# A change to a kernel

A Trainium2 kernel in raw Bass. Each change is traced through the code before it is run; then its result is given, and at the end why.

## The inputs

From the reference program:

~~~python
D_MODEL = 1024
BATCH = 1
SEQ = 256
DEPTH = 1
CHUNK = 64
Q_BLOCK = 128
SB_HEADS = 8
SB_HEAD_DIM = 64
SB_WIDTH = SB_HEADS * SB_HEAD_DIM
RW_HEADS = 8
RW_HEAD_DIM = 64
RW_WIDTH = RW_HEADS * RW_HEAD_DIM
W_LORA = 64
A_LORA = 64
G_LORA = 128
GN_EPS = RW_HEAD_DIM * 1e-5
N_BRANCH = 2
SB_COLS = 3 * SB_WIDTH
RW_COLS = 3 * RW_WIDTH + W_LORA + A_LORA + G_LORA
GATE_COLS = N_BRANCH * D_MODEL
IN_COLS = SB_COLS + RW_COLS + GATE_COLS
D_FF = ((8 * D_MODEL + 3 * 256 - 1) // (3 * 256)) * 256
RMS_EPS = 1e-6
D_MIX = D_MODEL
POOL_WIDTH = D_MIX // 4
POOL_WINDOWS = (2, 4, 8, 16)
N_POOL_GROUPS = len(POOL_WINDOWS)
POOL_GROUP_DIM = POOL_WIDTH // N_POOL_GROUPS
SSD_WIDTH = D_MIX - POOL_WIDTH
SSD_HEAD_DIM = 64
SSD_HEADS = SSD_WIDTH // SSD_HEAD_DIM
SSD_GROUPS = 4
SSD_HEADS_PER_GROUP = SSD_HEADS // SSD_GROUPS
SSD_STATE = 128
SSD_CONV = 4
SSD_CHUNK = 128
SSD_CONV_DIM = SSD_WIDTH + 2 * SSD_GROUPS * SSD_STATE
N_EXPERT_GROUPS = 4
EXPERTS_PER_GROUP = 8
TOP_K = 2
def setup_inputs(seed=0):
    out = dict(first_inputs(seed))
    for name, value in second_inputs(seed + 1).items():
        if name != "x":
            out[name + "_2"] = value
    return out
def setup_inputs(seed=0):
    import zlib
    import numpy as np
    out = dict(_drawn_inputs(seed))
    spreads = {}
    factors = {'lnx_b': 3.911, 'conv_b_2': 3.17, 'b_group_2': 8.0, 'b_router_2': 4.998, 'd_skip_2': 3.068}
    for name, (base, spread) in spreads.items():
        noise = np.random.default_rng([zlib.crc32(name.encode()), seed]).standard_normal(out[name].shape)
        drawn = base * np.exp(spread * noise) if base else spread * noise
        out[name] = __import__('jax').numpy.asarray(drawn.astype(out[name].dtype))
    for name, factor in factors.items():
        out[name] = (out[name] * factor).astype(out[name].dtype)
    return out
~~~

## The kernel

This version passes the check below. Parts that the changes do not touch are left out, as marked.

~~~python
import numpy as np
import concourse.bass as bass
from concourse import mybir
from contextlib import ExitStack
F32 = mybir.dt.float32
F32R = mybir.dt.float32r
U8 = mybir.dt.uint8
I32 = mybir.dt.int32
ALU = mybir.AluOpType
ACT = mybir.ActivationFunctionType
AX = mybir.AxisListType
P = 128
SEQ = 256
NT = SEQ // P
D = 1024
KD = D // P
HEADS = 8
DH = 64
WID = HEADS * DH
PAIRS = HEADS // 2
CH = 64
# ... lines 22 to 24 left out
KF = FF // P
# ... lines 26 to 36 left out
EXPERTS = 32
EG = 4
# ... lines 39 to 43 left out
CAP = 64
RING = 3
# ... lines 46 to 55 stand in the diff
        at += w
    return out, at
CONST, NCONST = const_layout()
def host_constants():
    c = np.zeros((P, NCONST), np.float32)
    i, j = np.arange(P)[:, None], np.arange(P)[None, :]
    same = (i // CH) == (j // CH)
    def put(name, v):
        a, b = CONST[name]
        c[:, a:b] = v
    put("ident", i == j)
    put("ones", 1.0)
# ... lines 68 to 74 stand in the diff
    a, b = CONST["head_sum"]
    s = np.zeros((P, PAIRS, HEADS), np.float32)
    t = np.zeros((P, PAIRS, P), np.float32)
# ... lines 78 to 86 left out
    put("thirty_second", 1.0 / 32)
    put("rev_group", np.tile(EG - np.arange(EG), NT)[None, :])
    put("rev_expert", np.tile(EXPERTS - np.arange(EXPERTS), NT)[None, :])
# ... lines 90 to 102 stand in the diff
    out = np.zeros((P, GRP, SEQ + P), np.float32)
    for g, w in enumerate(WINDOWS):
        band = ((s <= t) & (s > t - w)) / np.minimum(t + 1, w) - (s == t)
# ... lines 106 to 114 left out
def par_columns():
    out, block, at = {}, [], 0
# ... lines 117 to 123 left out
def ada_banks(turn):
    return ([("as", ADA_EARLY[turn - 1])] if turn else []) + ([("ad", ADA_EARLY[turn])] if turn < len(ADA_EARLY) else [])
def plan_banks():
    o = [("par", 0)] + [("hT", 0, kk) for kk in range(4)]
    for mm in RW_ORDER:
# ... lines 129 to 133 left out
    o += [("z", h) for h in range(HEADS)] + [("v", i) for i in range(NT)]
    o += [("tok", 0, a) for a in range(4)]
    for mm in range(2):
# ... lines 137 to 161 stand in the diff
    o += [("mg", dm) for dm in range(KD)]
    o += [("mo", i, n) for n in range(2) for i in range(NT)]
# ... lines 164 to 184 left out
ADA_EARLY = (0, 1, 2, 3, 4, 5, 10, 11)
# ... lines 186 to 188 left out
QTOK = 4 * SEQ
NORM1, RW, PROJ, PREP, TOKENS, WKV, GATES, MERGE, POST1, FFN, DOWN, PROJ2, CONV, SCAN, MIXED, MOE = range(16)
# ... lines 191 to 197 stand in the diff
    ("kT", QTOK, RW, TOKENS), ("vT", QTOK, RW, TOKENS), ("b", QTOK, PROJ, TOKENS),
# ... lines 199 to 209 stand in the diff
    ("fT", KF * SEQ, FFN, DOWN), ("fh", KF * SEQ, FFN, DOWN), *[(f"hrw{n}", SLOT, RW, (PROJ, PROJ, RW)[n]) for n in range(3)],
    ("hh0", KD * SEQ, RW, PROJ), ("hl0", KD * SEQ, RW, PROJ),
    *[(f"hi{n}", SLOT, GATES, PROJ2) for n in range(3)],
# ... lines 213 to 231 left out
PLACED = {
# ... lines 233 to 240 left out
    "oneT": 17472, "gate": 17728, "lg": 17792, "dif": 17920, "xn3": 17920, "gup": 18432, "kh": 18432,
    "gates3": 18432, "acs": 18432, "ea": 18480, "da": 18512, "dtmp": 18544, "dt": 18576, "parrow": 18944, "u": 18944,
    "vp": 19456, "hh0": 19456, "hi2": 19456, "ew2_5": 19968, "a": 21504, "btok": 21504, "ew2_0": 22016, "bh": 22528,
# ... lines 244 to 250 stand in the diff
    at = {name: (PLACED[name], PLACED[name] + w) for name, w, _, _ in BUFFERS}
    for a, _, first, last in BUFFERS:
# ... lines 253 to 258 left out
def build(nc, A, out):
    BANK = plan_banks()
    ctx = ExitStack()
    with ctx:
        sems = {}
        def S(name):
            if name not in sems:
                sems[name] = ctx.enter_context(nc.semaphore(name))
            return sems[name]
        start = {}
        def sb(name, shape, dt=F32):
            start[name] = -(-nc.sbuf_base // 32) * 32
            return ctx.enter_context(nc.sbuf_tensor(name, shape, dt))
# ... lines 272 to 278 stand in the diff
        small = sb("small", [P, 616])
        crowded = sb("crowded", [P, 1], I32)
# ... lines 281 to 284 left out
        bank = [ctx.enter_context(nc.psum_tensor(f"bank{b}", [P, 512], F32)) for b in range(8)]
        bank_full = [S(f"bank_full{b}") for b in range(8)]
        bank_free = [S(f"bank_free{b}") for b in range(8)]
        def K(name):
            a, b = CONST[name]
            return con[:, a:b]
# ... lines 291 to 298 stand in the diff
            assert at[0] <= 616
            return small[:, at[0] - w:at[0]]
        ss, ms, sd, rstd = ([tiny(4) for _ in range(7)] for _ in range(4))
        omu, total, pc, modc = tiny(14), tiny(16), tiny(16), tiny(48)
# ... lines 303 to 305 left out
        def B(name, *dims):
            a, b = where[name]
            ap = arena[:, a:b]
            if len(dims) == 1:
                return ap.rearrange("p (a b) -> p a b", a=dims[0])
            if len(dims) == 2:
                return ap.rearrange("p (a b c) -> p a b c", a=dims[0], b=dims[1])
            if len(dims) == 3:
                return ap.rearrange("p (a b c d) -> p a b c d", a=dims[0], b=dims[1], c=dims[2])
            return ap
        junk, first_junk, parrow, cb = B("junk"), B("first_junk"), B("parrow", NPAR), B("cb", KD)
        g1, g2, wua, gup, npost, fpost, fin = (B(n) for n in ("g1", "g2", "wua", "gup", "npost", "fpost", "fin"))
        xn = [B(f"xn{n}", NT) for n in range(4)]
        osb, gT, bon, tmp, bh, kh, kT, vT, bT = (B(n, 4) for n in ("osb", "gT", "bon", "tmp", "bh", "kh", "kT", "vT", "b"))
# ... lines 320 to 322 left out
        kr = B("kr", PAIRS, NT, 2)
        az, rz = B("az", HEADS), B("rz", HEADS)
        vp, zb = B("vp", NT, HEADS), B("zb", NT, HEADS)
# ... lines 326 to 332 stand in the diff
        mo, dno, fT, sil = B("mo", NT), B("dno", NT), B("fT", KF), B("sil", 2)
        hi, hi_rw = ([rounded(f"{b}_high{n}", [SLOT], "arena", where[f"{b}{n}"][0]) for n in range(3)] for b in ("hi", "hrw"))
# ... lines 335 to 354 left out
        one, oneT = rounded("one_r", [NT, 2 * P], "arena", where["one"][0]), rounded("one_turned", [SEQ], "arena", where["oneT"][0])
# ... lines 356 to 361 left out
        def write(pe, key):
            b, turn = BANK[key]
            if turn:
                pe.wait_ge(bank_free[b], turn)
            return bank[b]
        def full(key):
            return bank_full[BANK[key][0]], 1
        def filled(eng, key):
            b, turn = BANK[key]
            eng.wait_ge(bank_full[b], turn + 1)
            return bank[b]
        def free(key):
            return bank_free[BANK[key][0]], 1
        def drained(eng, key):
            b, turn = BANK[key]
            eng.wait_ge(bank_free[b], turn + 1)
# ... lines 378 to 386 left out
        for c, last in enumerate((("qk", 1), ("qk", 3), ("v", 1))):
# ... lines 388 to 420 left out
        for n, (key, parts, last) in enumerate(W):
# ... lines 422 to 567 left out
        def _(pe):
# ... lines 569 to 723 left out
            def ada_sum(c):
                drained(pe, ("ad", c))
                ps = write(pe, ("as", c))
                if c in SPREAD_CHUNKS:
                    o = 64 * (c % 2)
                    for k in range(KD):
                        last = mm(ps[o:o + 64, k:k + 1], modp[c][:, 64 * k:64 * k + 64], K("thirty_second")[:, 0:1],
                                  start=True, stop=True)
                elif c in COLUMN_CHUNKS:
                    for j in range(4):
                        last = mm(ps[:, j:j + 1], modp[c][:, j * P:(j + 1) * P], K("thirty_second")[:, 0:1],
                                  start=True, stop=True)
                else:
                    last = mm(ps[:, 0:512], K("thirty_second"), modp[c], start=True, stop=True)
                last.then_inc(*full(("as", c)))
            def ada(turn):
                if turn:
                    ada_sum(ADA_EARLY[turn - 1])
                if turn < len(ADA_EARLY):
                    ada_chunk(ADA_EARLY[turn])
# ... lines 744 to 767 left out
            for j in range(2):
                gate_ps = write(pe, ("ga", j))
                for h in range(4 * j, 4 * j + 4):
# ... lines 771 to 782 left out
                    mm(ps[:, SEQ:SEQ + P], K("neg_suffix"), rz[:, h, SEQ:SEQ + P], start=False, stop=True,
                       skip_group_check=True).then_inc(*full(("l", h)))
# ... lines 785 to 787 left out
            for p in range(PAIRS):
# ... lines 789 to 792 left out
                for h in range(2):
                    d = DH * h
                    n = 2 * p + h
                    mm(ps[d:d + DH, 0:SEQ], vtok[:, 0, n * DH:(n + 1) * DH], az[:, n, 0:SEQ], start=True, stop=False,
                       skip_group_check=True)
                    last = mm(ps[d:d + DH, P:SEQ], vtok[:, 1, n * DH:(n + 1) * DH], az[:, n, SEQ:SEQ + P],
                              start=False, stop=True, skip_group_check=True)
# ... lines 800 to 912 stand in the diff
                    last = mm(ps[:, h * SEQ:(h + 1) * SEQ], K("head_mean"), yT[:, 2 * j + h, :], start=True, stop=True)
# ... lines 914 to 926 left out
            def branch_out(dm, half):
                ps = write(pe, ("mg", dm)) if half == 0 else bank[BANK["mg", dm][0]]
                wkey, src = (("sb_out", (osb_hi, osb_lo)), ("rw_out", (orw_hi, orw_lo)))[half]
# ... lines 930 to 1310 left out
        def _(act):
# ... lines 1312 to 1436 left out
            def to_tokens(i):
                ps = filled(act, ("tok", i, 0))
                A_(zb[:, i, :, DH:P], ps[:, :].rearrange("p (h d) -> p h d", h=HEADS), ACT.Copy).then_inc(*free(("tok", i, 0)))
                ps = filled(act, ("tok", i, 1))
                A_(btok[:, i, :], ps[:, :], ACT.Copy).then_inc(*free(("tok", i, 1)))
# ... lines 1442 to 1451 left out
            def ada_rows(c):
                ps = filled(act, ("ad", c))
                dst, src = modp[c], ps[:, :]
                if c in SPREAD_CHUNKS:
                    dst, src = dst.rearrange("p (k q) -> p q k", k=KD), src.rearrange("p (q k) -> p q k", k=KD)
                A_(dst, src, ACT.Copy).then_inc(*free(("ad", c)))
            for p in range(PAIRS):
                if p == 2:
# ... lines 1460 to 1490 stand in the diff
            A_(hT_hi[3][:, :, :], hT[:, :, :], ACT.Copy).then_inc(S("h3_high"), 1)
# ... lines 1492 to 1495 left out
            A_(osb_hi[:, :, :], osb, ACT.Copy).then_inc(S("osb_high"), 1)
# ... lines 1497 to 1499 left out
            A_(nmr[0:HEADS, :], nmr[0:HEADS, :], ACT.Sqrt).then_inc(S("y_sd"), 1)
# ... lines 1501 to 1505 left out
            act.wait_ge(S("orw"), 1)
            A_(orw_hi[:, :, :], orw, ACT.Copy).then_inc(S("orw_high"), 1)
# ... lines 1508 to 1510 left out
            for dm in range(KD):
                act.wait_ge(S("merged"), dm + 1)
                A_(merged_hi[:, dm, :], gates[dm], ACT.Copy).then_inc(S("merged_high"), 1)
# ... lines 1514 to 1707 left out
            with act.Else():
                with act.Fori(0, EP) as it:
                    for x in range(2):
                        for i in range(NT):
                            act.wait_ge(S("hidden"), it * 8 + (4 * x + 2 * i + 2))
                            A_(sa[:, i, :], bank[4 + 2 * i][:, :], ACT.Silu).then_inc(S("sa"), 1)
                        for i in range(NT):
                            act.wait_ge(S("turns"), it * 4 + (2 * x + i + 1))
                            A_(acT[:, i, :, :], bank[4 + 2 * i][:, :].rearrange("p (f t) -> p f t", f=KE), ACT.Copy
                               ).then_inc(S("turned"), 1)
# ... lines 1718 to 1727 left out
            act.dma_start(out_tok[:, 1, 512:D], xres[:, 1, 512:D]).then_inc(S("stored"), 16)
        @block.gpsimd
        def _(pool):
            pool.wait_ge(S("csil"), 1)
            nc.gpsimd.tensor_copy(cb, csil.unsqueeze(2).to_broadcast([P, KD, 32])).then_inc(S("cb"), 1)
            strict = K("strict").unsqueeze(1).unsqueeze(1).to_broadcast([P, 4, 2, P])
# ... lines 1734 to 1736 left out
            for half in range(2):
                pool.wait_ge(S("att_ln"), half + 1)
                hs = slice(4 * half, 4 * half + 4)
                nc.gpsimd.tensor_tensor(rz[:, hs, :], rz[:, hs, :], az[:, hs, :], ALU.add).then_inc(S("att_sum"), 1)
                pool.wait_ge(S("att_sum"), half + 1)
                nc.gpsimd.tensor_tensor(diagonal(rz, half), diagonal(rz, half), strict, ALU.mult).then_inc(S("att_sp"), 1)
# ... lines 1743 to 1754 stand in the diff
            for c in range(KF // 2):
# ... lines 1756 to 1759 left out
        def _(dve):
# ... lines 1761 to 1766 left out
            def cast(ap, *shape):
                return ap.to_broadcast(list(shape))
            sq_seen = [0]
            def inverse_root(n, halves):
                sq_seen[0] += NT * halves
                dve.wait_ge(S("sq"), sq_seen[0])
                src = ss[n][:, 0:NT]
                if halves == 2:
                    v = ss[n].rearrange("p (i h) -> p i h", h=2)
                    link(V.tensor_tensor(ms[n][:, 0:NT], v[:, :, 0], v[:, :, 1], ALU.add))
                    src = ms[n][:, 0:NT]
                V.tensor_scalar(ms[n][:, 0:NT], src, 1.0 / D, EPS, ALU.mult, ALU.add).then_inc(S("ms"), 1)
                dve.wait_ge(S("sd"), WHOLE_NORM[n])
                link(V.reciprocal(rstd[n][:, 0:NT], sd[n][:, 0:NT]))
            def pre_norm(n, s, spread=False):
                inverse_root(n, 1)
                for i in range(NT):
                    dst, src = xn[s][:, i, :], xres[:, i, :]
                    if spread:
                        dst, src = dst.rearrange("t (k p) -> t k p", k=KD), src.rearrange("t (p k) -> t k p", k=KD)
# ... lines 1787 to 1872 left out
                    link(V.tensor_copy(lvl[:, :], B("lvlf")))
# ... lines 1874 to 1913 left out
            V.tensor_tensor(kr[:, :, :, 1, :], by_tile(rT), by_tile(aT), ALU.mult).then_inc(S("kr_r"), 1)
            dve.wait_ge(S("e_exc"), 1)
            V.scalar_tensor_tensor(kr[:, :, :, 0, :], by_tile(kkT), -1.0, by_tile(lw), ALU.mult, ALU.mult).then_inc(S("kr_k"), 1)
            dve.wait_ge(S("e_inv"), 1)
            V.tensor_tensor(bh, bT, tmp, ALU.mult)
            V.tensor_tensor(kh, kT, tmp, ALU.mult).then_inc(S("bk_hat"), 1)
            V.tensor_tensor(ch, cast(tot.unsqueeze(3), P, 4, 4, CH), ch, ALU.subtract).then_inc(S("to_end"), 1)
            dve.wait_ge(S("e_suf"), 1)
            V.tensor_tensor(bT, bT, cum, ALU.mult)
            V.tensor_tensor(kT, kT, cum, ALU.mult).then_inc(S("bk_bar"), 1)
# ... lines 1924 to 1937 left out
            def to_tokens(i):
# ... lines 1939 to 1946 stand in the diff
                V.tensor_scalar(az[:, h, :], ps[:, 0:384], 0.0, None, ALU.min).then_inc(*free(("l", h)))
# ... lines 1948 to 1954 stand in the diff
                    o, k0 = 64 * (c % 2), 8 * (c // 2)
                    V.tensor_tensor(modc[o:o + 64, k0:k0 + KD], ps[o:o + 64, 0:KD], b_perm[o:o + 64, k0 - 24:k0 - 24 + KD],
                                    ALU.add).then_inc(*free(("as", c)))
                elif c in COLUMN_CHUNKS:
                    V.tensor_tensor(modc[:, 4 * c:4 * c + 4], ps[:, 0:4], par("b_ada_2", 4 * c, 4), ALU.add).then_inc(*free(("as", c)))
                else:
                    g = (g1 if c < 6 else g2)[:, 512 * (c % 2):512 * (c % 2) + 512]
# ... lines 1962 to 2015 stand in the diff
                                ps[:, :].rearrange("p (a b) -> p a b", a=2), ALU.subtract).then_inc(*free(("m", j)))
# ... lines 2017 to 2023 left out
            V.tensor_scalar(nmr[0:HEADS, :], ps[0:HEADS, 0:SEQ], 1.0 / DH, GN_EPS, ALU.mult, ALU.add).then_inc(*free(("vn",)))
            dve.wait_ge(S("y_sd"), 1)
            V.reciprocal(nmr[0:HEADS, :], nmr[0:HEADS, :]).then_inc(S("y_inv"), 1)
# ... lines 2027 to 2040 left out
            V.tensor_tensor(orw, yT, gT, ALU.mult).then_inc(S("orw"), 1)
            dve.wait_ge(S("orw_high"), 1)
            V.tensor_tensor(orw_lo[:, :, :], orw, orw_hi[:, :, :].bitcast(F32), ALU.subtract).then_inc(S("orw_low"), 1)
# ... lines 2044 to 2324 left out
            V.tensor_tensor(one_flat, slot, of_quad(posq, 0), ALU.is_equal).then_inc(S("one"), 1)
# ... lines 2326 to 2348 left out
                    V.tensor_tensor(one_flat, slot, of_quad(posq, t), ALU.is_equal).then_inc(S("one"), 1)
# ... lines 2350 to 2458 left out
~~~

## The check

Each version is built for the chip and then run in the instruction-level simulator with its race detector on. The run must end, and the outputs must be finite and agree with the reference within bounds. A version can fail by a data race, a semaphore race, a deadlock, NaN or inf, wrong values, a read of memory that it has not written, or a refusal by the build. The simulator fills memory that was never written with NaN and refuses most reads of bytes that still belong to an earlier tile.

## Change 1, to the kernel above

~~~diff
--- before.py
+++ after.py
@@ -46,10 +46,10 @@
 LEVELS = 6
 NPAR = 3
 def const_layout():
-    names = [("ident", P), ("ones", P), ("neg_suffix", P), ("neg_ones", P), ("strict", P), ("gram_mask", 4 * P),
+    names = [("ident", P), ("ones", P), ("neg_suffix", P), ("neg_ones", P), ("strict", P), ("gram_mask", 4 * CH),
              ("head_block", P), ("head_mean", P), ("scan_reset", SEQ), ("head_sum", PAIRS * HEADS),
              ("head_spread", PAIRS * P), ("causal", P), ("after", P), ("thirty_second", P),
-             ("rev_group", NT * EG), ("rev_expert", NT * EXPERTS), ("slot", CAP)]
+             ("rev_group", NT * EG), ("rev_expert", NT * EXPERTS), ("slot", CAP), ("eye", CH)]
     at, out = 0, {}
     for n, w in names:
         out[n] = (at, at + w)
@@ -68,7 +68,9 @@
     put("neg_suffix", -1.0 * (i >= j))
     put("neg_ones", -1.0)
     put("strict", i < j)
-    put("gram_mask", np.concatenate([same & (i < j), same & (i <= j)] * 2, axis=1))
+    r, t = i % CH, np.arange(CH)[None, :]
+    put("gram_mask", np.concatenate([r < t, r <= t] * 2, axis=1))
+    put("eye", r == t)
     put("head_block", same)
     put("head_mean", same / DH)
     put("scan_reset", (np.arange(SEQ) % CH != 0)[None, :])
@@ -90,13 +92,13 @@
     put("slot", 1.0 + np.arange(CAP)[None, :])
     return c
 def host_level_masks():
-    i, j = np.arange(P)[:, None], np.arange(P)[None, :]
-    m = np.zeros((P, 2, LEVELS, P), np.float32)
+    i, j = np.arange(CH)[:, None], np.arange(CH)[None, :]
+    m = np.zeros((P // CH, CH, 2, LEVELS, CH), np.float32)
     for n in range(LEVELS):
         s = 1 << n
         low = (i // (2 * s) == j // (2 * s)) & ((i // s) % 2 == 1) & ((j // s) % 2 == 0)
-        m[:, 0, n] = low
-        m[:, 1, n] = low.T
+        m[:, :, 0, n] = low
+        m[:, :, 1, n] = low.T
     return m.reshape(P, -1)
 def host_bands():
     t, s = np.arange(SEQ)[None, :], np.arange(SEQ)[:, None]
@@ -137,25 +139,18 @@
         o += [("ga", mm)] + [("l", h) for h in range(4 * mm, 4 * mm + 4)]
     o += [("tok", 1, a) for a in range(4)]
     o += [("o", 0), ("o", 1)] + ada_banks(0) + [("o", 2), ("o", 3)]
-    ada = 1
-    for i in range(NT):
-        o += [("g", i, h) for h in range(HEADS)]
-        o += [("n", i, q) for q in range(2)]
-        for lv in range(1, LEVELS):
-            o += [("x", i, lv, q) for q in range(2)]
-            if lv % 2:
-                o += ada_banks(ada)
-                ada += 1
-            for q in range(2):
-                o += ([("d", i, lv, q)] if lv < LEVELS - 1 else []) + [("dt", i, lv, q)]
-        o += [("w1", i, q) for q in range(2)]
-        o += ada_banks(ada)
-        ada += 1
-        o += [("u", i, q) for q in range(2)]
-        if i == 0:
-            o += [("ry", 0), ("psi", 0), ("psi", 1), ("phi", 1), ("y", 0), ("s", 1)]
-        else:
-            o += [("ry", 1), ("psi", 2), ("phi", 2), ("s", 2), ("y", 1)]
+    both = [(i, q) for i in range(NT) for q in range(2)]
+    o += [("g", i, q, e) for i, q in both for e in range(2)] + ada_banks(1)
+    o += [("n", i, q) for i, q in both]
+    for lv in range(1, LEVELS):
+        o += [("x", i, lv, q) for i, q in both] + ada_banks(lv + 1)
+        for i, q in both:
+            o += ([("d", i, lv, q)] if lv < LEVELS - 1 else []) + [("dt", i, lv, q)]
+    o += [("w1", i, q) for i, q in both] + ada_banks(LEVELS + 1)
+    o += [("u", i, q) for i, q in both] + ada_banks(LEVELS + 2)
+    o += [("ry", 0, c) for c in range(2)] + [("psi", 0), ("psi", 1), ("phi", 1)]
+    o += [("ry", 1, c) for c in range(2)] + [("psi", 2), ("phi", 2)]
+    o += [("y", 0, 0), ("y", 0, 1), ("s", 1), ("y", 1, 0), ("y", 1, 1), ("s", 2)]
     o += [("m", mm) for mm in range(2)]
     o += [("ga", mm) for mm in range(2, 5)] + [("vn",)]
     o += [("ga", mm) for mm in range(5, 7)] + [("vb", mm) for mm in range(2)] + [("ga", 7)]
@@ -191,7 +186,7 @@
 BUFFERS = [
     ("junk", D, MERGE, MIXED), ("first_junk", D, NORM1, NORM1), ("parrow", NPAR * P, NORM1, RW), ("g1", D, PREP, MIXED), ("g2", D, PREP, MOE),
     ("wua", WID, NORM1, RW), ("gup", WID, NORM1, RW), ("cb", KD * 32, NORM1, MIXED), ("npost", D, MERGE, POST1),
-    ("xn0", NT * D, NORM1, NORM1), ("lvlf", 2 * LEVELS * P, NORM1, RW),
+    ("xn0", NT * D, NORM1, NORM1), ("lvlf", 2 * LEVELS * CH, NORM1, RW),
     ("osb", QTOK, TOKENS, MERGE), ("gT", QTOK, RW, GATES), ("bon", QTOK, PROJ, GATES),
     ("tmp", QTOK, RW, GATES), ("nmr", SEQ, RW, GATES),
     ("kr", 2 * QTOK, PROJ, WKV), ("bh", QTOK, PROJ, WKV), ("kh", QTOK, PROJ, WKV),
@@ -199,11 +194,11 @@
     ("rT", QTOK, RW, PROJ), ("lora", 2 * SEQ, RW, RW), ("a", QTOK, RW, PROJ), ("lw", QTOK, RW, PROJ),
     ("kk", QTOK, RW, PROJ), ("cum", QTOK, RW, PROJ), ("qk", 2 * QTOK, PROJ, TOKENS), ("v", NT * WID, PREP, TOKENS),
     ("az", HEADS * 384, PREP, TOKENS), ("rz", HEADS * 384, PREP, TOKENS),
-    ("vp", NT * HEADS * P, TOKENS, WKV), ("btok", NT * WID, TOKENS, WKV), ("ktok", NT * WID, TOKENS, WKV),
+    ("vp", NT * HEADS * DH, TOKENS, WKV), ("btok", NT * WID, TOKENS, WKV), ("ktok", NT * WID, TOKENS, WKV),
     ("zb", NT * HEADS * P, TOKENS, WKV),
-    ("modp", 2 * 512, TOKENS, GATES), ("gm", HEADS * 4 * P, WKV, WKV), ("dd", HEADS * P, WKV, WKV),
-    ("ddT", HEADS * P, WKV, WKV), ("xx", HEADS * P, WKV, WKV), ("up", HEADS * DH, WKV, WKV),
-    ("tk", HEADS * DH, WKV, WKV), ("phi", 2 * PAIRS * P, WKV, WKV), ("psi", 3 * PAIRS * P, WKV, WKV),
+    ("modp", 2 * 512, TOKENS, GATES), ("gm", NT * HEADS * 4 * CH, WKV, WKV), ("dd", NT * HEADS * CH, WKV, WKV),
+    ("ddT", NT * HEADS * CH, WKV, WKV), ("xx", NT * HEADS * CH, WKV, WKV), ("up", NT * HEADS * DH, WKV, WKV),
+    ("tk", NT * HEADS * DH, WKV, WKV), ("phi", 2 * PAIRS * DH, WKV, WKV), ("psi", 3 * PAIRS * DH, WKV, WKV),
     ("ry", QTOK, WKV, WKV), ("y", QTOK, WKV, GATES),
     ("orw", QTOK, GATES, MERGE), ("gates0", 4 * SEQ, TOKENS, POST1), *[(f"gates{n}", 4 * SEQ, GATES, POST1) for n in range(1, 4)],
     ("mo", NT * D, POST1, POST1), ("xn1", NT * D, POST1, FFN), ("fpost", D, FFN, DOWN),
@@ -244,7 +239,7 @@
     "cum": 23552, "gates0": 23552, "hh1": 23552, "dno": 23552, "wp": 23552, "sz": 24064, "xh": 24064, "tmp": 24576,
     "g1": 25600, "lw": 25600, "gtmp": 26112, "g2": 26624, "lvlf": 26624, "junk": 27648, "bon": 27648, "fin": 27648,
     "osb": 28672, "kk": 28672, "fpost": 28672, "ysq": 28672, "one": 28672, "acT": 29184, "modp": 29696, "xn1": 29696,
-    "xn2": 29696, "ew2_4": 30208, "kT": 30720, "tk": 30720, "orw": 30720, "ry": 31232, "sil": 31744, "cb": 32256,
+    "xn2": 29696, "ew2_4": 30208, "kT": 30720, "tk": 20480, "orw": 30720, "ry": 31232, "sil": 31744, "cb": 32256,
     "gateq": 32256, "rs": 32320, "nmr": 32512,
 }
 def place(limit):
@@ -272,7 +267,7 @@
         def rounded(name, shape, buffer, words=0):
             return nc.alloc_sbuf_tensor_at(name, [P] + shape, F32R, offset=start[buffer] + 4 * words)
         con = sb("con", [P, NCONST])
-        lvl = sb("lvl", [P, 2 * LEVELS * P], U8)
+        lvl = sb("lvl", [P, 2 * LEVELS * CH], U8)
         parcol = sb("parcol", [P, PARBLOCK[-1]])
         xres = sb("xres", [P, NT, D])
         hT = sb("hT", [P, KD, SEQ])
@@ -291,8 +286,8 @@
         def par(name, n=0, w=1):
             return parcol[:, PARCOL[name] + n:PARCOL[name] + n + w]
         def lmask(lv, turned):
-            m = lvl[:, (turned * LEVELS + lv) * P:(turned * LEVELS + lv + 1) * P]
-            return m.unsqueeze(1).to_broadcast([P, 4, P])
+            m = lvl[:, (turned * LEVELS + lv) * CH:(turned * LEVELS + lv + 1) * CH]
+            return m.unsqueeze(1).to_broadcast([P, 4, CH])
         at = [0]
         def tiny(w):
             at[0] += w
@@ -326,7 +321,7 @@
         btok, ktok = B("btok", NT), B("ktok", NT)
         modp = {c: (junk[:, 512 * (c % 2):512 * (c % 2) + 512] if c in ADA_LATE else B("modp", 2)[:, c % 2])
                 for c in ADA_EARLY + ADA_LATE}
-        gm, dd, ddT, xx, up, tk = (B(n, HEADS) for n in ("gm", "dd", "ddT", "xx", "up", "tk"))
+        gm, dd, ddT, xx, up, tk = (B(n, NT, HEADS) for n in ("gm", "dd", "ddT", "xx", "up", "tk"))
         phi, psi = B("phi", 2, PAIRS), B("psi", 3, PAIRS)
         ryT, yT, orw = B("ry", PAIRS), B("y", PAIRS), B("orw", PAIRS)
         gates = [B(f"gates{j // 4}", 4)[:, j % 4] for j in range(16)]
@@ -800,113 +795,139 @@
                 last.then_inc(*full(("o", p)))
             pe.wait_ge(S("bk_hat"), 1)
             pe.wait_ge(S("kr_r"), 1)
-            chunk = 1
-            for i in range(NT):
-                for h in range(HEADS):
-                    o, p = DH * (h % 2), h // 2
-                    ps = write(pe, ("g", i, h))
-                    right = kr[o:o + DH, p, i, :, :].rearrange("p s t -> p (s t)")
-                    mm(ps[:, 0:2 * P], bh[o:o + DH, p, i * P:(i + 1) * P], right, start=True, stop=True)
-                    mm(ps[:, 2 * P:4 * P], kh[o:o + DH, p, i * P:(i + 1) * P], right, start=True,
-                       stop=True).then_inc(*full(("g", i, h)))
-                def group(key, q, left, right):
-                    ps = write(pe, key)
-                    for j in range(4):
-                        last = mm(ps[:, j * P:(j + 1) * P], left(4 * q + j), right(4 * q + j), start=True, stop=True)
-                    last.then_inc(*full(key))
-                for q in range(2):
-                    for h in range(4):
-                        drained(pe, ("g", i, 4 * q + h))
-                    group(("n", i, q), q, lambda h: gm[:, h, 0:P], lambda h: ident)
-                for lv in range(1, LEVELS):
-                    for q in range(2):
-                        if lv == 1:
-                            drained(pe, ("n", i, q))
-                            pe.wait_ge(S("dt_first"), 2 * i + q + 1)
-                        else:
-                            drained(pe, ("d", i, lv - 1, q))
-                            drained(pe, ("dt", i, lv - 1, q))
-                        group(("x", i, lv, q), q, lambda h: gm[:, h, 0:P], lambda h: dd[:, h, :])
-                    if lv % 2:
-                        ada(chunk)
-                        chunk += 1
-                    for q in range(2):
-                        drained(pe, ("x", i, lv, q))
-                        if lv < LEVELS - 1:
-                            group(("d", i, lv, q), q, lambda h: ddT[:, h, :], lambda h: xx[:, h, :])
-                        group(("dt", i, lv, q), q, lambda h: xx[:, h, :], lambda h: ddT[:, h, :])
+            half = [slice(CH * c, CH * c + CH) for c in range(2)]
+            both = [(i, q) for i in range(NT) for q in range(2)]
+            CROSS = ((0, 0), (1, 1), (0, 1), (1, 0))
+            def grams(i, q):
+                ps = [write(pe, ("g", i, q, e)) for e in range(2)]
+                for a in range(2):
+                    p = 2 * q + a
+                    for n, src in enumerate((bh, kh)):
+                        for e, c in CROSS:
+                            w = slice(4 * CH * a + 2 * CH * n, 4 * CH * a + 2 * CH * (n + 1))
+                            last = mm(ps[e][half[c], w].rearrange("s (x t) -> s x t", x=2),
+                                      src[half[e], p, i * P + CH * c:i * P + CH * (c + 1)],
+                                      kr[half[e], p, i, :, half[c]], start=True, stop=True)
+                            if a == 1 and n == 1 and (e, c) in CROSS[2:]:
+                                last.then_inc(*full(("g", i, q, e)))
+            def group(key, q, left, right, w=CH):
+                ps = write(pe, key)
+                for j in range(4):
+                    for r in half:
+                        last = mm(ps[r, j * w:(j + 1) * w], left(4 * q + j, r), right(4 * q + j, r), start=True, stop=True)
+                last.then_inc(*full(key))
+            for i, q in both:
+                grams(i, q)
+            ada(1)
+            for i, q in both:
+                for e in range(2):
+                    drained(pe, ("g", i, q, e))
+                group(("n", i, q), q, lambda h, r: gm[r, i, h, 0:CH], lambda h, r: K("eye")[r, :])
+            for lv in range(1, LEVELS):
+                for i, q in both:
+                    if lv == 1:
+                        drained(pe, ("n", i, q))
+                        pe.wait_ge(S("dt_first"), 2 * i + q + 1)
+                    else:
+                        drained(pe, ("d", i, lv - 1, q))
+                        drained(pe, ("dt", i, lv - 1, q))
+                    group(("x", i, lv, q), q, lambda h, r: gm[r, i, h, 0:CH], lambda h, r: dd[r, i, h, :])
+                ada(lv + 1)
+                for i, q in both:
+                    drained(pe, ("x", i, lv, q))
+                    if lv < LEVELS - 1:
+                        group(("d", i, lv, q), q, lambda h, r: ddT[r, i, h, :], lambda h, r: xx[r, i, h, :])
+                    group(("dt", i, lv, q), q, lambda h, r: xx[r, i, h, :], lambda h, r: ddT[r, i, h, :])
+            for i in range(NT):
                 for a in range(4):
                     drained(pe, ("tok", i, a))
-                for q in range(2):
-                    group(("w1", i, q), q, lambda h: gm[:, h, 2 * P:3 * P], lambda h: vp[:, i, h, :])
-                ada(chunk)
-                chunk += 1
-                for q in range(2):
-                    drained(pe, ("w1", i, q))
-                    drained(pe, ("dt", i, LEVELS - 1, q))
-                    group(("u", i, q), q, lambda h: ddT[:, h, :], lambda h: zb[:, i, h, :])
+            for i, q in both:
+                group(("w1", i, q), q, lambda h, r: gm[r, i, h, 2 * CH:3 * CH], lambda h, r: vp[r, i, h, :])
+            ada(LEVELS + 1)
+            for i, q in both:
+                drained(pe, ("w1", i, q))
+                drained(pe, ("dt", i, LEVELS - 1, q))
+                group(("u", i, q), q, lambda h, r: ddT[r, i, h, :], lambda h, r: zb[r, i, h, :], P)
+            ada(LEVELS + 2)
+            def at(p):
+                return slice(p * CH, (p + 1) * CH)
+            def ry_of(i):
                 for q in range(2):
                     drained(pe, ("u", i, q))
-                ps = write(pe, ("ry", i))
+                ps = [write(pe, ("ry", i, c)) for c in range(2)]
+                for p in range(PAIRS):
+                    for c, e in CROSS:
+                        h = 2 * p + e
+                        last = mm(ps[c][half[e], at(p)], tk[half[c], i, h, :], gm[half[c], i, h, CH:2 * CH], start=True, stop=True)
+                        if p == PAIRS - 1 and (c, e) in CROSS[2:]:
+                            last.then_inc(*full(("ry", i, c)))
+            def psi_of(*chunks):
+                ps = {k: write(pe, ("psi", k)) for k in chunks}
+                for p in range(PAIRS):
+                    for n in range(2):
+                        for c, e in CROSS:
+                            for k in chunks:
+                                if k % 2 == c:
+                                    i, h = k // 2, 2 * p + e
+                                    left, right = ((btok, up[half[c], i, h, :]), (ktok, vp[half[c], i, h, :]))[n]
+                                    last = mm(ps[k][half[e], at(p)], left[half[c], i, h * DH:(h + 1) * DH], right,
+                                              start=(n == 0), stop=(n == 1))
+                                    if p == PAIRS - 1 and n == 1 and (c, e) in CROSS[2:]:
+                                        last.then_inc(*full(("psi", k)))
+            def phi_of(k):
+                i, c = k // 2, k % 2
+                ps = write(pe, ("phi", k))
                 for h in range(HEADS):
-                    o, p = DH * (h % 2), h // 2
-                    last = mm(ps[o:o + DH, p * P:(p + 1) * P], tk[:, h, :], gm[:, h, P:2 * P], start=True, stop=True)
-                last.then_inc(*full(("ry", i)))
-                def psi_of(c):
-                    r = slice(CH * (c % 2), CH * (c % 2) + CH)
-                    ps = write(pe, ("psi", c))
+                    last = mm(ps[half[h % 2], at(h // 2)], tk[half[c], i, h, :], btok[half[c], i, h * DH:(h + 1) * DH],
+                              start=True, stop=True)
+                last.then_inc(*full(("phi", k)))
+            def state(c):
+                drained(pe, ("s", c - 1) if c > 1 else ("psi", 0))
+                drained(pe, ("psi", c))
+                drained(pe, ("phi", c))
+                ps = write(pe, ("s", c))
+                for p in range(PAIRS):
+                    for r in half:
+                        last = mm(ps[r, at(p)], phi[r, c - 1, p, :], psi[r, c - 1, p, :], start=True, stop=True)
+                last.then_inc(*full(("s", c)))
+            def y_inside(i):
+                for c in range(2):
+                    ps = write(pe, ("y", i, c))
                     for p in range(PAIRS):
-                        f = slice(p * P, (p + 1) * P)
-                        mm(ps[:, f], btok[r, i, f], up[r, 2 * p:2 * p + 2, :].rearrange("p h d -> p (h d)"),
-                           start=True, stop=False)
-                        last = mm(ps[:, f], ktok[r, i, f], vp[r, i, 2 * p:2 * p + 2, 0:DH], start=False, stop=True)
-                    last.then_inc(*full(("psi", c)))
-                def phi_of(c):
-                    r = slice(CH * (c % 2), CH * (c % 2) + CH)
-                    ps = write(pe, ("phi", c))
-                    for p in range(PAIRS):
-                        f = slice(p * P, (p + 1) * P)
-                        last = mm(ps[:, f], tk[r, 2 * p:2 * p + 2, :].rearrange("p h d -> p (h d)"), btok[r, i, f],
-                                  start=True, stop=True)
-                    last.then_inc(*full(("phi", c)))
-                def state(c):
-                    drained(pe, ("s", c - 1) if c > 1 else ("psi", 0))
-                    drained(pe, ("psi", c))
-                    pe.wait_ge(S("phi"), c)
-                    ps = write(pe, ("s", c))
-                    for p in range(PAIRS):
-                        last = mm(ps[:, p * P:(p + 1) * P], phi[:, c - 1, p, :], psi[:, c - 1, p, :], start=True, stop=True)
-                    last.then_inc(*full(("s", c)))
-                def y_of():
-                    ps = write(pe, ("y", i))
-                    for h in range(HEADS):
-                        o, p = DH * (h % 2), h // 2
-                        dst = ps[o:o + DH, p * P:(p + 1) * P]
-                        mm(dst, up[:, h, :], gm[:, h, P:2 * P], start=(p == 0), stop=False, skip_group_check=True)
-                        mm(dst, vp[:, i, h, 0:DH], gm[:, h, 3 * P:4 * P], start=False, stop=False, skip_group_check=True)
-                    drained(pe, ("ry", i))
-                    for c in (2 * i, 2 * i + 1):
-                        if c == 0:
-                            continue
-                        drained(pe, ("psi", 0) if c == 1 else ("s", c - 1))
-                        for p in range(PAIRS):
-                            t = slice(p * P + CH * (c % 2), p * P + CH * (c % 2) + CH)
-                            last = mm(ps[:, t], psi[:, c - 1, p, :], ryT[:, p, c * CH:(c + 1) * CH], start=False,
-                                      stop=True, skip_group_check=True)
-                    last.then_inc(*full(("y", i)))
-                if i == 0:
-                    psi_of(0)
-                    psi_of(1)
-                    phi_of(1)
-                    y_of()
-                    state(1)
-                else:
-                    psi_of(2)
-                    phi_of(2)
-                    state(2)
-                    y_of()
-            for i in range(NT):
-                drained(pe, ("y", i))
+                        for n in range(2):
+                            for e in range(2):
+                                h = 2 * p + e
+                                left, n0 = ((up, CH), (vp, 3 * CH))[n]
+                                last = mm(ps[half[e], at(p)], left[half[c], i, h, :], gm[half[c], i, h, n0:n0 + CH],
+                                          start=(p == 0 and n == 0), stop=False, skip_group_check=True)
+                    last.then_inc(*(full(("y", i, c)) if (i, c) == (0, 0) else (S("y_inside"), 1)))
+            def y_before(k):
+                i, c = k // 2, k % 2
+                pe.wait_ge(S("y_inside"), k)
+                drained(pe, ("ry", i, c))
+                drained(pe, ("psi", 0) if k == 1 else ("s", k - 1))
+                ps = bank[BANK["y", i, c][0]]
+                for p in range(PAIRS):
+                    for r in half:
+                        last = mm(ps[r, at(p)], psi[r, k - 1, p, :], ryT[r, p, k * CH:(k + 1) * CH], start=False,
+                                  stop=True, skip_group_check=True)
+                last.then_inc(*full(("y", i, c)))
+            ry_of(0)
+            psi_of(0, 1)
+            phi_of(1)
+            ry_of(1)
+            psi_of(2)
+            phi_of(2)
+            y_inside(0)
+            state(1)
+            y_before(1)
+            y_inside(1)
+            state(2)
+            y_before(2)
+            y_before(3)
+            for i in range(NT):
+                for c in range(2):
+                    drained(pe, ("y", i, c))
             for j in range(2):
                 ps = write(pe, ("m", j))
                 for h in range(2):
@@ -1460,31 +1481,29 @@
                     ada_rows(0)
                 ps = filled(act, ("o", p))
                 A_(osb[:, p, :], ps[:, 0:SEQ], ACT.Copy).then_inc(*free(("o", p)))
-            c = 1
-            for i in range(NT):
-                for lv in range(1, LEVELS):
-                    for q in range(2):
-                        ps = filled(act, ("x", i, lv, q))
-                        A_(xx[:, 4 * q:4 * q + 4, :], ps[:, :].rearrange("p (h t) -> p h t", h=4), ACT.Copy
-                           ).then_inc(*free(("x", i, lv, q)))
-                    if lv % 2:
-                        if c < len(ADA_EARLY):
-                            ada_rows(ADA_EARLY[c])
-                        c += 1
-                for q in range(2):
-                    ps = filled(act, ("w1", i, q))
-                    A_(zb[:, i, 4 * q:4 * q + 4, 0:DH], ps[:, :].rearrange("p (h t) -> p h t", h=4)[:, :, 0:DH], ACT.Copy
-                       ).then_inc(*free(("w1", i, q)))
-                if c < len(ADA_EARLY):
-                    ada_rows(ADA_EARLY[c])
-                c += 1
-                for q in range(2):
-                    ps = filled(act, ("u", i, q))
-                    v = ps[:, :].rearrange("p (h t) -> p h t", h=4)
-                    A_(up[:, 4 * q:4 * q + 4, :], v[:, :, 0:DH], ACT.Copy)
-                    A_(tk[:, 4 * q:4 * q + 4, :], v[:, :, DH:P], ACT.Copy).then_inc(*free(("u", i, q)))
-                ps = filled(act, ("y", i))
-                A_(yT[:, :, i * P:(i + 1) * P], ps[:, :].rearrange("p (h t) -> p h t", h=4), ACT.Copy).then_inc(*free(("y", i)))
+            both = [(i, q) for i in range(NT) for q in range(2)]
+            def four(ps, w):
+                return ps[:, 0:4 * w].rearrange("p (h t) -> p h t", h=4)
+            ada_rows(ADA_EARLY[1])
+            for lv in range(1, LEVELS):
+                for i, q in both:
+                    ps = filled(act, ("x", i, lv, q))
+                    A_(xx[:, i, 4 * q:4 * q + 4, :], four(ps, CH), ACT.Copy).then_inc(*free(("x", i, lv, q)))
+                ada_rows(ADA_EARLY[lv + 1])
+            for i, q in both:
+                ps = filled(act, ("w1", i, q))
+                A_(zb[:, i, 4 * q:4 * q + 4, 0:DH], four(ps, CH), ACT.Copy).then_inc(*free(("w1", i, q)))
+            ada_rows(ADA_EARLY[LEVELS + 1])
+            for i, q in both:
+                ps = filled(act, ("u", i, q))
+                v = four(ps, P)
+                A_(up[:, i, 4 * q:4 * q + 4, :], v[:, :, 0:DH], ACT.Copy)
+                A_(tk[:, i, 4 * q:4 * q + 4, :], v[:, :, DH:P], ACT.Copy).then_inc(*free(("u", i, q)))
+            for i in range(NT):
+                for c in range(2):
+                    ps = filled(act, ("y", i, c))
+                    t = i * P + CH * c
+                    A_(yT[:, :, t:t + CH], four(ps, CH), ACT.Copy).then_inc(*free(("y", i, c)))
             for j in range(2):
                 drained(act, ("m", j))
             A_(tmp, yT, ACT.Square).then_inc(S("y_sq"), 1)
@@ -1743,12 +1762,11 @@
             for half in range(2):
                 pool.wait_ge(S("att_x"), half + 1)
                 nc.gpsimd.tensor_tensor(diagonal(az, half), diagonal(az, half), strict, ALU.mult).then_inc(S("att_w"), 1)
-            eye = K("ident").unsqueeze(1).to_broadcast([P, HEADS, P])
-            for i in range(NT):
-                for key in [("o", p) for p in range(PAIRS)] if i == 0 else [("y", 0)]:
-                    drained(pool, key)
-                nc.gpsimd.tensor_copy(dd, eye).then_inc(S("eye"), 1)
-                nc.gpsimd.tensor_copy(ddT, eye).then_inc(S("eye"), 1)
+            eye = K("eye").unsqueeze(1).to_broadcast([P, NT * HEADS, CH])
+            for p in range(PAIRS):
+                drained(pool, ("o", p))
+            for x in (dd, ddT):
+                nc.gpsimd.tensor_copy(x.rearrange("p i h t -> p (i h) t"), eye).then_inc(S("eye"), 1)
             for dm in range(KD):
                 drained(pool, ("mg", dm))
                 nc.gpsimd.tensor_tensor(gates[dm], gates[dm], gates[KD + dm], ALU.add).then_inc(S("merged"), 1)
@@ -1939,8 +1957,7 @@
                 ps = filled(dve, ("tok", i, 2))
                 V.tensor_copy(ktok[:, i, :], ps[:, :]).then_inc(*free(("tok", i, 2)))
                 ps = filled(dve, ("tok", i, 3))
-                V.memset(vp[:, i, :, DH:P], 0.0)
-                V.tensor_copy(vp[:, i, :, 0:DH], ps[:, :].rearrange("p (h d) -> p h d", h=HEADS)).then_inc(*free(("tok", i, 3)))
+                V.tensor_copy(vp[:, i, :, :], ps[:, :].rearrange("p (h d) -> p h d", h=HEADS)).then_inc(*free(("tok", i, 3)))
             to_tokens(0)
             for h in range(HEADS):
                 ps = filled(dve, ("l", h))
@@ -1948,7 +1965,8 @@
             to_tokens(1)
             def heads4(ps):
                 return ps[:, :].rearrange("p (h t) -> p h t", h=4)
-            blocks = cast(K("head_block").unsqueeze(1), P, PAIRS, P)
+            def four(ps):
+                return ps[:, 0:4 * CH].rearrange("p (h t) -> p h t", h=4)
             def ada_sum(c):
                 ps = filled(dve, ("as", c))
                 if c in SPREAD_CHUNKS:
@@ -1962,54 +1980,67 @@
                     V.tensor_tensor(g, g, ps[:, :], ALU.add).then_inc(*free(("as", c)))
             dve.wait_ge(S("gate_in"), 48)
             dve.wait_ge(S("pc"), 1)
-            c = 1
-            for i in range(NT):
-                for h in range(HEADS):
-                    ps = filled(dve, ("g", i, h))
-                    V.tensor_tensor(gm[:, h, :], ps[:, :], K("gram_mask"), ALU.mult).then_inc(*free(("g", i, h)))
-                dve.wait_ge(S("eye"), 2 * i + 2)
-                for q in range(2):
+            both = [(i, q) for i in range(NT) for q in range(2)]
+            gram_mask = cast(K("gram_mask").unsqueeze(1), P, 2, 4 * CH)
+            for i, q in both:
+                for e in range(2):
+                    ps = filled(dve, ("g", i, q, e))
+                    V.tensor_tensor(gm[:, i, 4 * q + e:4 * q + 4:2, :], ps[:, :].rearrange("p (a t) -> p a t", a=2), gram_mask,
+                                    ALU.mult).then_inc(*free(("g", i, q, e)))
+            ada_sum(ADA_EARLY[0])
+            dve.wait_ge(S("eye"), 2)
+            for i, q in both:
+                hs = slice(4 * q, 4 * q + 4)
+                ps = filled(dve, ("n", i, q))
+                V.copy_predicated(dd[:, i, hs, :], lmask(0, 0), four(ps)).then_inc(*free(("n", i, q)))
+                for e in range(2):
+                    drained(dve, ("g", i, q, e))
+                V.copy_predicated(ddT[:, i, hs, :], lmask(0, 1), gm[:, i, hs, 0:CH]).then_inc(S("dt_first"), 1)
+            for lv in range(1, LEVELS):
+                ada_sum(ADA_EARLY[lv])
+                for i, q in both:
                     hs = slice(4 * q, 4 * q + 4)
-                    ps = filled(dve, ("n", i, q))
-                    V.copy_predicated(dd[:, hs, :], lmask(0, 0), heads4(ps)).then_inc(*free(("n", i, q)))
-                    drained(dve, ("g", i, 4 * q + 3))
-                    V.copy_predicated(ddT[:, hs, :], lmask(0, 1), gm[:, hs, 0:P]).then_inc(S("dt_first"), 1)
-                for lv in range(1, LEVELS):
-                    if lv % 2:
-                        ada_sum(ADA_EARLY[c - 1])
-                        c += 1
-                    for q in range(2):
-                        hs = slice(4 * q, 4 * q + 4)
-                        if lv < LEVELS - 1:
-                            ps = filled(dve, ("d", i, lv, q))
-                            V.copy_predicated(dd[:, hs, :], lmask(lv, 0), heads4(ps)).then_inc(*free(("d", i, lv, q)))
-                        ps = filled(dve, ("dt", i, lv, q))
-                        V.copy_predicated(ddT[:, hs, :], lmask(lv, 1), heads4(ps)).then_inc(*free(("dt", i, lv, q)))
-                ada_sum(ADA_EARLY[c - 1])
-                c += 1
-                ps = filled(dve, ("ry", i))
-                V.tensor_tensor(ryT[:, :, i * P:(i + 1) * P], heads4(ps), kr[:, :, i, 1, :], ALU.add).then_inc(*free(("ry", i)))
-                for k in (2 * i, 2 * i + 1):
-                    if k == 3:
-                        continue
-                    ps = filled(dve, ("psi", k))
-                    V.tensor_tensor(psi[:, k], heads4(ps), blocks, ALU.mult).then_inc(*free(("psi", k)))
-                k = i + 1
+                    if lv < LEVELS - 1:
+                        ps = filled(dve, ("d", i, lv, q))
+                        V.copy_predicated(dd[:, i, hs, :], lmask(lv, 0), four(ps)).then_inc(*free(("d", i, lv, q)))
+                    ps = filled(dve, ("dt", i, lv, q))
+                    V.copy_predicated(ddT[:, i, hs, :], lmask(lv, 1), four(ps)).then_inc(*free(("dt", i, lv, q)))
+            ada_sum(ADA_EARLY[LEVELS])
+            ada_sum(ADA_EARLY[LEVELS + 1])
+            def ry_out(i):
+                for c in range(2):
+                    ps = filled(dve, ("ry", i, c))
+                    t = i * P + CH * c
+                    V.tensor_tensor(ryT[:, :, t:t + CH], four(ps), kr[:, :, i, 1, CH * c:CH * c + CH], ALU.add
+                                    ).then_inc(*free(("ry", i, c)))
+            def psi_out(k):
+                ps = filled(dve, ("psi", k))
+                V.tensor_copy(psi[:, k], four(ps)).then_inc(*free(("psi", k)))
+            def phi_out(k):
                 ps = filled(dve, ("phi", k))
-                V.tensor_tensor(phi[:, k - 1], heads4(ps), blocks, ALU.mult).then_inc(*free(("phi", k)))
-                drained(dve, ("phi", k))
                 for p in range(PAIRS):
-                    ins = V.scalar_tensor_tensor(phi[:, k - 1, p, :], K("ident"), pc[:, 4 * p + k:4 * p + k + 1],
-                                                 phi[:, k - 1, p, :], ALU.mult, ALU.add)
-                ins.then_inc(S("phi"), 1)
+                    ins = V.scalar_tensor_tensor(phi[:, k - 1, p, :], K("eye"), pc[:, 4 * p + k:4 * p + k + 1],
+                                                 ps[:, p * CH:(p + 1) * CH], ALU.mult, ALU.add)
+                ins.then_inc(*free(("phi", k)))
+            def state_out(k):
                 ps = filled(dve, ("s", k))
                 drained(dve, ("psi", k))
-                V.tensor_tensor(psi[:, k], psi[:, k], heads4(ps), ALU.add).then_inc(*free(("s", k)))
+                V.tensor_tensor(psi[:, k], psi[:, k], four(ps), ALU.add).then_inc(*free(("s", k)))
+            ry_out(0)
+            psi_out(0)
+            psi_out(1)
+            phi_out(1)
+            ry_out(1)
+            psi_out(2)
+            phi_out(2)
+            state_out(1)
+            state_out(2)
             for c in (2, 3):
                 drained(dve, ("as", c))
             V.tensor_scalar(modc[:, 8:16], modc[:, 8:16], 1.0, None, ALU.add).then_inc(S("mod"), 1)
             for i in range(NT):
-                drained(dve, ("y", i))
+                for c in range(2):
+                    drained(dve, ("y", i, c))
             for j in range(2):
                 ps = filled(dve, ("m", j))
                 V.tensor_tensor(yT[:, 2 * j:2 * j + 2, :], yT[:, 2 * j:2 * j + 2, :],
~~~

### Trace

1. Inventory, in diff order.
- `const_layout`/`host_constants`: `gram_mask` goes from 4*P to 4*CH; `eye` is added at CH wide.
- `host_level_masks`: 64-wide masks in two stacked halves.
- `plan_banks`: both token tiles interleaved; keys `("g", i, q, e)`, `("ry", i, c)`, `("y", i, c)`.
- `BUFFERS`: `lvlf`, `vp`, `phi`, `psi` shrink; `up`, `tk` grow to 1024; `gm`, `dd`, `ddT`, `xx` keep their totals.
- `PLACED`: `tk` moves from 30720 to 20480.
- `lvl`, `lmask` and the `B(...)` views: 64-wide and indexed by tile.
- PE: 64x64 matmuls, new order, new semaphore `y_inside`.
- ACT: `x`, `w1`, `u`, `y` drains reordered.
- Pool: `dd`, `ddT` seeded once.
- DVE: `vp` memset removed; mask, copy and state steps rewritten; semaphore `phi` removed.

2. Constants. `r = i % CH`, and the concatenation gives 4*64 = 256 columns, equal to `("gram_mask", 4 * CH)`. `r == t` is [128,64], equal to `eye`. The name `t` is reassigned by `t = np.zeros(...)` only after its use. The masks have shape (2,64,2,6,64), reshaped to [128,768], and `lvlf` and `lvl` hold 2*6*64 = 768. At the last level s = 32 and 2s = 64 = CH, so the chunk is covered. These agree.

3. Space. `gm` is 2*8*256 = 4096 as before; `dd` is 1024 as before. `vp` is now 19456..20480, `tk` 20480..21504, `btok` begins at 21504. `tk` fits exactly in the half that `vp` gave up. `up` doubles to 1024, and its address stands in the omitted part of `PLACED`, as do those of `psi` and `phi`. Overlap of `up` cannot be decided from the printed lines. This stays an open risk, without evidence of a fault.

4. Grams: do two row tiles meet in one bank × quadrant? The PSUM page of the Trainium skill says two TensorE writes from different row tiles of one tiling mode into one bank × quadrant collide when nothing orders them. `mm(ps[e][half[c], w]...` takes its operands from `half[e]`, so bank e sees only row tile e. Columns: a=0,n=0 is 0..128, a=1,n=1 is 384..512, inside 512. The increment is at a=1,n=1 for (0,1) and (1,0). Bank 0 receives (0,0) then (0,1); bank 1 receives (1,1) then (1,0). Both increments sit on the last write of their bank.

5. DVE gram drain. Head is h = 2*(2q+a)+e = 4q+2a+e. The slice `4 * q + e:4 * q + 4:2` gives 4q+e and 4q+e+2; with e=1, q=1 these are 5 and 7. Shapes are [128,2,256] on all three operands, with one PSUM input. `drained(dve, ("g", i, q, e))` for both e precedes the same-engine read of `gm`. No stale read there.

6. Seeds. Pool fills `dd` and `ddT` over [P,16,64] once the four `o` banks are drained, and increments `eye` twice. DVE waits for 2, then copies. PE waits for `n` drained and `dt_first`: (0,0)→1, (0,1)→2, (1,0)→3, (1,1)→4, the same order as the DVE loop. Both tiles now own separate slices, so the removed second seeding has no user.

7. `group`. Each `r` uses row tile r and output half r: the same bank, different quadrants. Each matmul has `start=True`, and nothing accumulates, so clearing bits loses no sums. For `u`, w=128 and four blocks fill 512; `zb` is 128 wide. `w1` writes 256 columns, and ACT reads `four(ps, CH)`, exactly those.

8. Levels. Lv 1: `x` reads `dd`, ACT writes `xx` and frees; PE waits for `("x",...)`, issues `d` then `dt`. DVE rewrites `dd` after `d` is full and `ddT` after `dt`; `x`, which reads `dd`, precedes `d` in PE order, the readers of `ddT` are `d` and `dt` itself, and the tensor-engine page states that MATMULs complete in program order. Lv 3 repeats this. Lv 5 omits `d` in plan, PE and DVE alike.

9. Modulation order. Does any engine await a later turn? Plan and PE both run turns 1, then 2..6, 7, 8. ACT copies indices 1, 2..6, 7. DVE sums 0, 1..5, 6, 7. At lv 1 PE issues the sum for index 1 after the `x` groups, and DVE takes it before `d`. The last sum, index 7, comes from `ada(8)`, after ACT has drained `ad` index 7 ahead of `u`. No cycle appears. `modp` alternates by parity; chunk c+2 becomes full only after the sum of c in PE order.

10. `ry`, `psi`, `phi`. In `ry_of`, bank c gets row tile c, and the last writes are (0,1) and (1,0), as incremented. In `psi_of(0, 1)`, each bank-and-half gets `start` at n=0, then n=1 adds, with no other start between in that quadrant pair. Psi 2 only matches c=0, so its increment is on (0,1). Head 2p+e goes to half e, columns 64p: the old diagonal blocks, so the `blocks` product is unneeded. `phi_out` uses `eye` in SBUF and `ps` in PSUM, one PSUM tensor, and increments on the last of four.

11. `y` accumulation. Does `start=(p == 0 and n == 0)` clear partials? Each half e starts once; the zero region is the bank × its quadrants, so e=1 does not touch e=0. For p≥1 the n=0 write finds bits clear and overwrites, then n=1 adds. `y_before` uses row tile r on half r, unlike row tile c inside; could they overlap in flight? `y_inside` reaches 1 at (0,1), 2 at (1,0), 3 at (1,1), and `pe.wait_ge(S("y_inside"), k)` waits for exactly that completion. Key (0,0) has no earlier state and signals full directly. The suspected collision is ordered away.

12. State order. PE writes ry00, ry01, psi0, psi1, phi1, ry10, ry11, psi2, phi2, y00, y01, s1, y10, y11, s2, which is the plan order. DVE drains the first nine in that order, then s1 and s2. `y_before(2)` waits for s1 before psi[1], `y_before(3)` for s2 before psi[2]; `state(2)` waits for s1, psi2, phi2. `phi_of` reads `tk`, ready since `("u", i, q)` was drained. The old wait on `S("phi")` went with its increment; draining phi replaces it. The assignment of keys to banks is not printed.

13. Leftovers. The memset wrote only columns that no longer exist; every `vp` column is copied. `y` is drained by ACT as four [128,4,64] pieces covering t = 0, 64, 128, 192, and DVE and PE wait for all four. Names such as `blocks` and old keys could have users in omitted lines; none is printed.

14. Weighing. No printed line leads to a fault. The riskiest new access is `y_before` accumulating into a bank from another row tile, closed by `pe.wait_ge(S("y_inside"), k)`. The remaining doubt is the unseen address of the enlarged `up`, which could bring an overlap or refusal. The forecast is that the version passes.

Verdict before the run: it passes the check (chance of passing: 84 in 100).

### Result

The version passed the check. It also gave the right result on a Trainium2 chip.

## Why change 1 passed

A near version failed with a data race:

~~~text
PsumBankConflict: PSUM bank conflict (core 0): PE WRITE(bank4) and the earlier PE WRITE(bank4) both use PSUM bank 4, partitions 0-31, and nothing orders them: the earlier instruction is PE instruction #1520 and engine PE is only synchronized with PE instructions through #1441. PSUM collision: two Tensor Engine matmuls from different row tiles (stationary operands at SBUF partitions 64 and 0, tiling mode 64x64) write the same PSUM bank quadrant (partitions 0-63 and 0-63) without ordering. The PE array runs different row tiles of one tiling mode concurrently; on trn2 this is NRT error 1004 (PSUM_COLLISION) at 4 or more fp32 columns per matmul and silently wrong sums at 1-2 columns.
[cut]
~~~

From that version to this one (the hunks that bear on the fault; one other is left out):

~~~diff
--- before.py
+++ after.py
@@ -891,7 +891,7 @@
                         last = mm(ps[r, at(p)], phi[r, c - 1, p, :], psi[r, c - 1, p, :], start=True, stop=True)
                 last.then_inc(*full(("s", c)))
-            def y_of(i):
-                ps = [write(pe, ("y", i, c)) for c in range(2)]
+            def y_inside(i):
                 for c in range(2):
+                    ps = write(pe, ("y", i, c))
                     for p in range(PAIRS):
                         for n in range(2):
@@ -899,19 +899,18 @@
                                 h = 2 * p + e
                                 left, n0 = ((up, CH), (vp, 3 * CH))[n]
-                                last = mm(ps[c][half[e], at(p)], left[half[c], i, h, :], gm[half[c], i, h, n0:n0 + CH],
+                                last = mm(ps[half[e], at(p)], left[half[c], i, h, :], gm[half[c], i, h, n0:n0 + CH],
                                           start=(p == 0 and n == 0), stop=False, skip_group_check=True)
-                    if (i, c) == (0, 0):
-                        last.then_inc(*full(("y", i, c)))
-                for c in range(2):
-                    k = 2 * i + c
-                    if k == 0:
-                        continue
-                    drained(pe, ("ry", i, c))
-                    drained(pe, ("psi", 0) if k == 1 else ("s", k - 1))
-                    for p in range(PAIRS):
-                        for r in half:
-                            last = mm(ps[c][r, at(p)], psi[r, k - 1, p, :], ryT[r, p, k * CH:(k + 1) * CH], start=False,
-                                      stop=True, skip_group_check=True)
-                    last.then_inc(*full(("y", i, c)))
+                    last.then_inc(*(full(("y", i, c)) if (i, c) == (0, 0) else (S("y_inside"), 1)))
+            def y_before(k):
+                i, c = k // 2, k % 2
+                pe.wait_ge(S("y_inside"), k)
+                drained(pe, ("ry", i, c))
+                drained(pe, ("psi", 0) if k == 1 else ("s", k - 1))
+                ps = bank[BANK["y", i, c][0]]
+                for p in range(PAIRS):
+                    for r in half:
+                        last = mm(ps[r, at(p)], psi[r, k - 1, p, :], ryT[r, p, k * CH:(k + 1) * CH], start=False,
+                                  stop=True, skip_group_check=True)
+                last.then_inc(*full(("y", i, c)))
             ry_of(0)
             psi_of(0, 1)
@@ -920,8 +919,11 @@
             psi_of(2)
             phi_of(2)
+            y_inside(0)
             state(1)
-            y_of(0)
+            y_before(1)
+            y_inside(1)
             state(2)
-            y_of(1)
+            y_before(2)
+            y_before(3)
             for i in range(NT):
                 for c in range(2):
~~~

The easiest place to break is the two-part sum in a `y` bank. `y_inside` writes bank (i, c) with stationary operands at `left[half[c], ...]`, so row tile c writes both output halves. `y_before` then writes `ps[r, at(p)]` from `psi[r, ...]`, so row tile r writes half r. For c = 1 the operand at partition 64 writes half 0, and afterwards the one at partition 0 does too; for c = 0 half 1 has the mirrored case. The PSUM page of the Trainium skill says software must order different row tiles on one bank and quadrant.

The line that does it is `pe.wait_ge(S("y_inside"), k)`. Increments arrive at (0,1), (1,0) and (1,1), making 1, 2 and 3, one for each k. Each sits on the last inside matmul of its bank.

The near version's `y_of` waited only for `ry` and `psi` or `s`, none of which implies that the inside matmuls had finished. Its message names stationary partitions 64 and 0, both writing partitions 0-63, with PE synchronized only through #1441 while the earlier write is #1520. That fits a c = 1 bank; which i is not printed. Elsewhere one bank takes one row tile (`grams`, `ry_of`, `psi_of`, `phi_of`) or row tile r stays on half r (`group`, `state`).

The trace in hindsight. The forecast was right. Step 11 decided it: it asked whether `y_before` could overlap the inside matmuls, counted `y_inside` as 1, 2 and 3, and closed on the wait. Steps 4, 7 and 10 kept the `grams`, `group` and `ry_of` banks to safe row-tile patterns; no step named the row tiles of `psi_of`, `phi_of` and `state`, which are safe as well. Steps 3, 12 and 13 left open the address of the enlarged `up`, the key-to-bank assignment, and users of removed names in omitted lines. The simulator pass shows that none of them fails in its run; the right result on the chip agrees.

To carry over. When matmuls are cut to 64x64 and one PSUM bank is accumulated in two phases, list the stationary start partition and output half of each phase. Where the row tile changes on the same half, look for a wait on an increment carried by the last matmul of the first phase.
